# A change to a kernel

A Trainium2 kernel in raw Bass. Each change is traced through the code before it is run; then its result is given, and at the end why.

## The inputs

From the reference program:

~~~python
D_MODEL = 1024
BATCH = 1
SEQ = 512
DEPTH = 1
MIX_WIDTH = D_MODEL
ATT_WIDTH = MIX_WIDTH // 2
ATT_HEAD_DIM = 64
ATT_HEADS = ATT_WIDTH // ATT_HEAD_DIM
ROT_DIM = ATT_HEAD_DIM // 4
ROPE_THETA = 500000.0
MOBA_BLOCK = 256
MOBA_TOPK = 3
Q_CHUNK = 128
MLSTM_WIDTH = MIX_WIDTH - ATT_WIDTH
MLSTM_HEADS = 4
MLSTM_HEAD_DIM = MLSTM_WIDTH // MLSTM_HEADS
MLSTM_CHUNK = 64
CONV_WIDTH = 4
NORM_EPS = 1e-6
IN_SPLITS = (ATT_WIDTH,) * 4 + (MLSTM_WIDTH,) * 5 + (MLSTM_HEADS,) * 2
kernel_name = 'hybrid_moba_mlstm_block'
_drawn_inputs = setup_inputs
def setup_inputs(seed: int = 0) -> dict:
    key = jax.random.key(seed)
    ks = jax.random.split(key, 12)
    f32 = jnp.float32
    nrm = lambda k, shape: jax.random.normal(k, shape, f32)
    in_cols = sum(IN_SPLITS)
    return {
        'x': nrm(ks[0], (BATCH, SEQ, D_MODEL)),
        'pre_norm_g': 1.0 + 0.05 * nrm(ks[1], (DEPTH, D_MODEL)),
        'w_in': nrm(ks[2], (DEPTH, D_MODEL, in_cols)) * D_MODEL ** -0.5,
        'mlstm_i_bias': 0.1 * nrm(ks[3], (DEPTH, MLSTM_HEADS)),
        'mlstm_f_bias': jnp.linspace(3.0, 6.0, MLSTM_HEADS, dtype=f32)[None, :] + 0.01 * nrm(ks[4], (DEPTH, MLSTM_HEADS)),
        'conv_w': nrm(ks[5], (DEPTH, CONV_WIDTH, 2 * MLSTM_WIDTH)) * CONV_WIDTH ** -0.5,
        'conv_b': 0.01 * nrm(ks[6], (DEPTH, 2 * MLSTM_WIDTH)),
        'attn_out_g': 1.0 + 0.05 * nrm(ks[7], (DEPTH, ATT_WIDTH)),
        'mlstm_out_g': 1.0 + 0.05 * nrm(ks[8], (DEPTH, MLSTM_WIDTH)),
        'w_out': nrm(ks[9], (DEPTH, MIX_WIDTH, D_MODEL)) * MIX_WIDTH ** -0.5,
        'post_norm_g': 1.0 + 0.05 * nrm(ks[10], (DEPTH, D_MODEL)),
    }
def setup_inputs(seed=0):
    import zlib
    import numpy as np
    out = dict(_drawn_inputs(seed))
    spreads = {}
    factors = {'mlstm_i_bias': 200.0, 'conv_b': 8.0, 'mlstm_out_g': 12.237, 'attn_out_g': 3.435}
    for name, (base, spread) in spreads.items():
        noise = np.random.default_rng([zlib.crc32(name.encode()), seed]).standard_normal(out[name].shape)
        drawn = base * np.exp(spread * noise) if base else spread * noise
        out[name] = jnp.asarray(drawn.astype(out[name].dtype))
    for name, factor in factors.items():
        out[name] = (out[name] * factor).astype(out[name].dtype)
    return out
~~~

## The kernel

This version passes the check below. Parts that the changes do not touch are left out, as marked.

~~~python
from contextlib import ExitStack
import numpy as np
import concourse.bass as bass
from concourse import mybir
F32 = mybir.dt.float32
F32R = mybir.dt.float32r
ALU = mybir.AluOpType
ACT = mybir.ActivationFunctionType
P = 128
SEQ = 512
D = 1024
NT = SEQ // P
NK = D // P
AW = 512
AH, DH = 8, 64
MH, MD = 4, 128
MV = MD + 2
ROT = DH // 4
# ... lines 19 to 25 left out
AQ, AK, AV, AZ, MQ, MK, MVC, MO, MZ, MG = (AW * i for i in range(10))
SLOTS = [("in", "cols", k, MVC) for k in range(NK)]
for _h, _c in enumerate((AZ, AK, AQ, AV)):
    for _m in (MQ, MK):
        SLOTS += [("in", "heads", k, _m + _h * MD) for k in (0, 4)]
    SLOTS += [("in", "cols", k, _c) for k in range(NK)]
for _c in (MZ, MO):
    SLOTS += [("in", "cols", k, _c) for k in range(NK)]
for _c in range(2):
    SLOTS += [("out", "cols", _r + k, _c * AW) for _r in (4, 0) for k in range(4)]
S_MV, S_AZ, S_AK, S_AQ, S_AV, S_MZ, S_MO, S_OUT = 0, 12, 24, 36, 48, 56, 64, 72
S_Q = (8, 20, 32, 44)
S_QK = S_Q[0]
NSLOT = len(SLOTS)
RAW = 4
RING = 8
AHEAD = 6
X_CHUNKS = ((0, 1), (1, 1), (2, 1), (3, 1), (4, 2), (6, 2))
# ... lines 44 to 49 stand in the diff
def on_pool(n):
    return n >= FIRST_ON_POOL
R_PRE, R_AG, R_MG, R_CB, R_CW, R_BIAS, R_END = 0, 8, 12, 16, 24, 56, 58
F_X = 0
F_E, F_PM, F_ACC, F_COS, F_SIN, F_U, F_END = 0, 1280, 2304, 3328, 3840, 4352, 5384
F_SM, F_P, F_YA, F_Y = 0, 1024, 2048, 3072
R_MV, R_QK, R_P, R_KT, R_V, R_SIZE = 0, 4160, 6208, 8768, 12864, 16960
# ... lines 57 to 60 left out
for _h, _g in enumerate(("az", "ak", "aq", "av")):
# ... lines 62 to 65 left out
UNIT_SLOT.update({("qk", n): S_Q[n // 2] + 2 * (n % 2) + 2 for n in range(2 * MH)})
ST_AT = [S_Q[h] + (10, 8, 8, 8)[h] for h in range(MH)]
PE_ST = {ST_AT[h] + j: (h, j) for h in range(MH) for j in range(NT)}
PE_PV = {ST_AT[h] + NT + t: (h, t) for h in range(MH) for t in range(NT)}
# ... lines 70 to 99 left out
TURN_BANK = 6
TURN_OF = {_turn[1:]: _n for _n, _turn in enumerate(TURNS)}
for _n, _turn in enumerate(TURNS):
# ... lines 103 to 110 left out
OUT_OF = {_out[:2]: _n for _n, _out in enumerate(OUT_ORDER)}
for _i, _c, _at, _sum_at in OUT_ORDER:
    if (_i, _c) == (NT - 1, 1):
# ... lines 114 to 118 left out
        continue
# ... lines 120 to 123 left out
for _i, (_mean, _end) in enumerate(((25, 26), (33, 34), (38, 38), (41, 41))):
# ... lines 125 to 138 left out
def _sharers():
    where, last, now = {}, {0: ("mz", 0), 1: ("mz", 1)}, 1
    for s in range(STEPS):
        for kind, what in [e for e in EVENTS.get(s, ()) if e[0] in ("z_part", "part") and e[1][-1] == 0]:
            if kind == "part" and what[0] == NT - 1:
                continue
# ... lines 145 to 153 left out
def score_at(s):
    return SEQ // 2 * (s % 4 // 2) if s >= FOURS_FROM else 0
def build(nc, x, pre_g, w_in, i_bias, f_bias, conv_w, conv_b, attn_g, mlstm_g, w_out, post_g, rope, out):
    with ExitStack() as ctx:
        def sb(name, shape, dt=F32):
            return ctx.enter_context(nc.sbuf_tensor(name, shape, dt))
        def sem(name):
            return ctx.enter_context(nc.semaphore(name))
        xT_hi = sb("xT_hi", [P, NK, SEQ], F32R)
        xT_lo = sb("xT_lo", [P, NK, SEQ], F32R)
        w_raw = sb("w_raw", [P, RAW, AW])
        w_hi = sb("w_hi", [P, RING, AW], F32R)
        w_lo = sb("w_lo", [P, RING, AW], F32R)
        farena = sb("farena", [P, F_END])
        rarena = sb("rarena", [P, R_SIZE], F32R)
        silu_az = sb("silu_az", [P, NT, AW])
        gy = sb("gy", [P, 2, NT, AW])
        stage = sb("stage", [P, NT, AW])
        rbc = sb("rbc", [P, SEQ])
        gains = sb("gains", [P, AW])
        ones = nc.const_aps.tensor(1.0, [P, 1], mybir.dt.bfloat16)
        ident = sb("ident", [P, P])
        causal = sb("causal", [P, SEQ])
        causalT = sb("causalT", [P, P])
        rope_sb = sb("rope_sb", [P, NT, 2 * ROT])
        prow = sb("prow", [R_AG, P])
        prow2 = sb("prow2", [P, P])
        pcol = sb("pcol", [P, R_END])
# ... lines 182 to 184 left out
        emt = sb("emt", [P, NT, MH])
# ... lines 186 to 211 left out
        bank = [ctx.enter_context(nc.psum_tensor(f"bank{i}", [P, 512], F32)) for i in range(8)]
# ... lines 213 to 222 left out
        x_sb = f_part(F_X, NT, D)
        decay = [f_part(F_E + P_AT[j], SEQ - P * j) for j in range(NT)]
        upad = f_part(F_U, 2, 516)
        cacc = f_part(F_ACC, 2, SEQ)
        pm = f_part(F_PM, 2, SEQ)
        qk_hi = r_part(R_QK, 2, SEQ)
        qk_lo = r_part(R_QK + 2 * SEQ, 2, SEQ)
        mv = r_part(R_MV, NT * MH, 2 * MV)
# ... lines 231 to 235 left out
        bcol = pcol[0:16, R_BIAS:R_END]
        by_dims, whole = stage, gate
        rope_t = [f_part(F_COS, SEQ), f_part(F_SIN, SEQ)]
        rope_flat = f_part(F_SIN, SEQ)[0:2 * ROT, :]
# ... lines 240 to 245 left out
        sm = f_part(F_SM, 2, SEQ)
        prob = f_part(F_P, 2, SEQ)
        ya = f_part(F_YA, 2, AW)
        yb = f_part(F_Y, 2, D)
        quarter = [slice(AW, AW + AW // 2), slice(AW + AW // 2, D)]
        kT_hi = r_part(R_KT, 4, SEQ)
        kT_lo = r_part(R_KT + 4 * SEQ, 4, SEQ)
        v_hl = r_part(R_V, NT * AH, 2 * DH)
        q_hi = r_part(R_QT, 4, SEQ)
        q_lo = r_part(R_QT + 4 * SEQ, 4, SEQ)
        pT = r_part(R_PT, 4, SEQ)
# ... lines 257 to 259 left out
        def out_home(n):
            pairs = r_part(R_OUT, 4, SEQ)
# ... lines 262 to 264 left out
            if n == 2:
                return blocks(wide[:, 0:AW]), blocks(wide[:, AW:])
# ... lines 267 to 269 left out
            if n in (12, 14):
                at = (3 - n // 14) * AH
                return v_hl[:, at:at + 4], v_hl[:, at + 4:at + 8]
            if n == 15:
                return kT_hi[:, :, (NT - 1) * P:], kT_lo[:, :, (NT - 1) * P:]
            return blocks(w_hi[:, n - 4]), blocks(w_lo[:, n - 4])
        kq_dram = nc.dram_tensor("kq_rows", (2, AH, DH, SEQ), F32, kind="Internal").ap()
# ... lines 277 to 282 stand in the diff
        rope_in = sem("rope_in")
        post_in = sem("post_in")
        raw_in = [sem(f"raw_in{r}") for r in range(RAW)]
        w_hi_done = sem("w_hi_done")
        w_lo_done = [sem(f"w_lo_done{q}") for q in range(2)]
        w_used = sem("w_used")
        consts = sem("consts")
        cleared = sem("cleared")
        par_ps = sem("par_ps")
        par_done = sem("par_done")
        xt_ps = sem("xt_ps")
        xt_hi = sem("xt_hi")
        xt_lo = sem("xt_lo")
# ... lines 296 to 305 left out
        par2_in = sem("par2_in")
        par2_clear = sem("par2_clear")
# ... lines 308 to 412 left out
        def store(sp, i):
            t = NT - 1 - i
            for c in range(2):
                cols = slice(c * AW, (c + 1) * AW)
                sp.wait_ge(out_ready, 2 * i + c + 1)
                sp.dma_start(out[0, t * P:(t + 1) * P, cols], xr[i][:, cols]).then_inc(out_done[i], 16)
        @block.sync
        def _(sp):
            x2 = x.rearrange("b s d -> (b s) d")
# ... lines 422 to 427 stand in the diff
                sp.dma_start(kq_dram[w, :, ROT * m:ROT * m + ROT, :], by_dims[:, m, :]).then_inc(kq_out[w], 16)
            def rows_back(w, m):
                sp.wait_ge(kq_out[w], 16 * NT)
                if w:
                    sp.wait_ge(kt_lo, NT)
                sp.dma_start(whole[:, m, :], kq_dram[w, 2 * m:2 * m + 2].rearrange("h d s -> (h d) s"))\
                    .then_inc(kq_moved[w], 16)
# ... lines 435 to 440 stand in the diff
                if kind == "cols":
                    src = w[0, k * P:(k + 1) * P, c:c + AW]
                    dst = w_raw[:, n % RAW, :]
                else:
                    src = w[0, k * P:(k + 4) * P, c:c + MD].rearrange("(k p) c -> p k c", p=P)
                    dst = w_raw[:, n % RAW, :].rearrange("p (k c) -> p k c", k=4)
                sp.dma_start(dst, src).then_inc(raw_in[n % RAW], 16)
                if n == NK - 1:
                    sp.dma_start(wg_raw[:], w_in[0, :, MG:MG + 8].rearrange("(k p) c -> p k c", p=P)).then_inc(wg_in, 16)
                if n == S_QK + 6:
                    sp.wait_ge(ssx_done, NT)
                    sp.dma_start(gains[:], attn_g.to_broadcast([P, AW])).then_inc(gain_in, 16)
# ... lines 453 to 460 left out
                if n == S_AQ + 4:
                    sp.wait_ge(az_gained, NT)
                    sp.dma_start(gains[:], mlstm_g.to_broadcast([P, AW])).then_inc(gain_in, 16)
            sp.wait_ge(v_lo_done, NT)
            sp.dma_start(post, post_g.to_broadcast([P, D])).then_inc(post_in, 16)
            def load_residual(i):
                t = NT - 1 - i
                sp.dma_start(xr[i], x2[t * P:(t + 1) * P, :]).then_inc(xr_in[i], 16)
            sp.wait_ge(ym_gated, NT)
            load_residual(0)
            load_residual(1)
            sp.wait_ge(turn_ps, TURN_OF["ym", NT - 1] + 1)
            load_residual(2)
            load_residual(3)
            store(sp, 0)
            store(sp, 1)
            store(sp, 2)
            sp.wait_ge(out_ready, 2 * NT - 1)
            sp.dma_start(out[0, 0:P, 0:AW], xr[NT - 1][:, 0:AW]).then_inc(out_done[NT - 1], 16)
            sp.wait_ge(out_ready, 2 * NT + 1)
            sp.dma_start(out[0, 0:P, quarter[1]], xr[NT - 1][:, quarter[1]]).then_inc(out_done[NT - 1], 16)
            for i in range(NT):
                sp.wait_ge(out_done[i], 32 + 16 * (i == NT - 1))
        @block.gpsimd
        def _(g):
            def rows_of(p):
                return p.rearrange("o (c p) -> (o c) p", p=P)
            g.memset(ident[:], 0.0).then_inc(cleared, 1)
            g.memset(prow2[:], 0.0).then_inc(par2_clear, 1)
# ... lines 490 to 504 stand in the diff
            g.memset(causalT[:], 0.0).then_inc(cleared, 1)
            g.memset(rows[7], 1.0).then_inc(cleared, 1)
            g.memset(upad[:, :, 0:KCONV - 1], 0.0).then_inc(cleared, 1)
            g.wait_ge(cleared, 5)
            g.memset(mhalf[:], -0.5).then_inc(consts, 1)
            g.wait_ge(ident_done, 1)
            g.affine_select(out=causal[:, SEQ - P:], in_=causal[:, SEQ - P:], compare_op=ALU.is_ge, fill=FAR, base=0,
                            pattern=[[-1, P]], channel_multiplier=1).then_inc(consts, 1)
            g.affine_select(out=causalT[:], in_=causalT[:], compare_op=ALU.is_ge, fill=FAR, base=0,
                            pattern=[[1, P]], channel_multiplier=-1).then_inc(consts, 1)
            g.affine_select(out=rows[7].rearrange("p (t c) -> p t c", t=NT),
                            in_=rows[7].rearrange("p (t c) -> p t c", t=NT), compare_op=ALU.is_ge, fill=0.0,
                            base=3, pattern=[[4, NT], [0, P]], channel_multiplier=-1).then_inc(consts, 1)
# ... lines 518 to 523 stand in the diff
            g.wait_ge(consts, 1)
            g.wait_ge(msx_done, 1)
            rsqrt(rx[:], msx[:]).then_inc(rx_done, 1)
            g.wait_ge(gmax_done, 1)
            g.tensor_tensor(rows[4], rows[1], rows[2], ALU.subtract).then_inc(grows_done, 1)
            g.wait_ge(grows_done, 1)
            g.dma_start(g_dram, rows[4]).then_inc(g_out, 16)
            g.wait_ge(g_out, 16)
            def decay_rows(h):
                if h:
                    g.wait_ge(pm_done, NT * h)
                for j in range(NT):
                    g.dma_start(decay[j], g_dram[4 * j + h:4 * j + h + 1, j * P:].to_broadcast([P, SEQ - j * P]))\
# ... lines 537 to 545 left out
            def cut(n):
# ... lines 547 to 551 left out
                if n < S_OUT:
                    g.tensor_tensor(w_lo[:, n % RING, :], w_raw[:, n % RAW, :], w_hi[:, n % RING, :].bitcast(F32),
                                    ALU.subtract).then_inc(w_lo_done[n % 2], 1)
                else:
                    hi, lo = out_home(n - S_OUT)
                    g.tensor_tensor(lo, blocks(w_raw[:, n % RAW, :]), hi.bitcast(F32),
                                    ALU.subtract).then_inc(w_lo_done[n % 2], 1)
# ... lines 559 to 563 left out
            for q in range(2):
                g.dma_start(rope_t[q], rope_dram[q:q + 1].to_broadcast([AH, ROT, SEQ])).then_inc(rope_spread, 16)
            for t in range(NT):
                g.wait_ge(az_done, t + 1)
                g.wait_ge(gain_in, 16)
                g.tensor_tensor(silu_az[:, t, :], silu_az[:, t, :], gains[:], ALU.mult).then_inc(az_gained, 1)
            for h in range(1, MH):
# ... lines 571 to 574 left out
            for b in range(S_MZ + 2, LAST_SLOT + 1):
                cut(b + AHEAD)
                if b == S_MZ + 3:
                    head_rsqrt(2 * MH - 2)
                if b == S_MZ + 5:
                    head_rsqrt(2 * MH - 1)
            def ym_gain(t):
                g.wait_ge(ym_done, 2 * MH)
                g.wait_ge(gain_in, 32)
                g.tensor_tensor(ym[:, t, :], ym[:, t, :], gains[:], ALU.mult).then_inc(ym_gained, 1)
            def ym_gate(n):
# ... lines 586 to 588 left out
                g.tensor_tensor(gate[:, t, :], gate[:, t, :], ym[:, t, :], ALU.mult).then_inc(gate_done, 1)
            def ya_norm(i):
# ... lines 591 to 593 left out
                g.tensor_tensor(yv, yv, rrec[:, AH * i:AH * i + AH].unsqueeze(2).to_broadcast([P, AH, DH]),
                                ALU.mult).then_inc(ya_done, 1)
# ... lines 596 to 613 left out
        def az_evac(a, t):
            projected(a, "az", t)
            a.wait_ge(ssx_done, NT)
            a.activation(silu_az[:, t, :], bank[t][:], ACT.Silu, scale=rx[:, t:t + 1]).then_inc(az_done, 1)
        def mz_evac(a, t):
# ... lines 619 to 621 left out
            a.activation(gate[:, t, :], bank[t][:], ACT.Tanh, scale=rx_half[:, t:t + 1]).then_inc(mz_done, 1)
        def z_evac(a, n):
# ... lines 624 to 629 left out
            a.activation(tmp[:, n % 2, :], shared("z", n)[:], ACT.Tanh, scale=rx_half[:, t:t + 1]).then_inc(z_done, 1)
        @block.scalar
        def _(a):
            def cut(n):
                if n >= NSLOT:
                    return
                a.wait_ge(raw_in[n % RAW], 16 * (n // RAW + 1))
                if n >= RING:
                    a.wait_ge(w_used, n - RING + 1)
                hi, raw = w_hi[:, n % RING, :], w_raw[:, n % RAW, :]
# ... lines 640 to 653 stand in the diff
            def mv_high(t):
                projected(a, "mv", t)
                a.wait_ge(rx_done, 1)
# ... lines 657 to 664 stand in the diff
                x_hi(k)
                if k >= 6:
                    x_squares(k - 6)
            x_squares(2)
            x_squares(3)
            for n in range(RING, RING + 4):
                cut(n)
            a.wait_ge(gate_ps, 1)
            a.wait_ge(gate_clear, 1)
            a.activation(gate_low_rows, bank[7][P // 2:, :], ACT.Copy).then_inc(gate_split, 1)
# ... lines 675 to 677 left out
            a.activation(rows[0], gate_rows[32:48, :], ACT.Abs, bias=bcol[:, 1:2]).then_inc(absf_done, 1)
            a.wait_ge(absf_done, 1)
            a.activation(rows[1], rows[0], ACT.Exp, scale=-1.0).then_inc(expf_done, 1)
            a.activation(rows[6], gate_rows[0:16, :], ACT.Identity, bias=bcol[:, 0:1]).then_inc(igate_done, 1)
            def decays(h, j):
                a.wait_ge(g_masked, NT * h + j + 1)
                a.activation(decay[j], decay[j], ACT.Exp, bias=aT[:, j, 4 * j + h:4 * j + h + 1])\
                    .then_inc(decay_done, 1)
            def rope_scale():
                a.wait_ge(rope_in, 16)
                a.wait_ge(rx_done, 1)
                for t in range(NT):
                    a.activation(rope_sb[:, t, :], rope_sb[:, t, :], ACT.Copy, scale=rx[:, t:t + 1]).then_inc(rope_scaled, 1)
            def rope_evac():
                a.wait_ge(rope_ps, 1)
                a.activation(rope_flat, bank[6][0:2 * ROT, :], ACT.Copy).then_inc(rope_flat_done, 1)
            def conv_silu(n):
# ... lines 695 to 699 left out
                a.activation(qk_hi[:, n % 2, :], cacc[:, n % 2, :], ACT.Copy).then_inc(qk_hi_done, 1)
            def pm_high(h, j):
                n = h * NT + j
                w = SEQ - P * j
# ... lines 704 to 706 left out
                a.activation(pm_hi[:, P_AT[j]:P_AT[j] + w], pm[:, n % 2, 0:w], ACT.Copy).then_inc(pm_hi_done, 1)
            def k_high(m):
                a.wait_ge(kq_moved[0], 16 * NT)
                a.activation(kT_hi[:, m, :], whole[:, m, :], ACT.Copy).then_inc(kt_hi, 1)
            def v_copy(t):
                projected(a, "av", t)
                a.wait_ge(kq_out[1], 16 * NT)
                a.activation(stage[:, t, :], bank[t][:], ACT.Copy, scale=rx[:, t:t + 1]).then_inc(v_raw, 1)
            def v_high(t):
                a.wait_ge(v_raw, t + 1)
                a.activation(v_hl[:, t * AH:(t + 1) * AH, 0:DH], stage[:, t, :].rearrange("p (h d) -> p h d", h=AH),
                             ACT.Copy).then_inc(v_hi_done, 1)
            def q_high(m):
                a.wait_ge(kq_moved[1], 16 * NT)
                a.wait_ge(mpv_ps, MH * NT)
                a.activation(q_hi[:, m, :], whole[:, m, :], ACT.Copy).then_inc(qt_hi, 1)
            def turn_high(n):
# ... lines 724 to 726 left out
                a.activation(xT_hi[:, k:k + 4, t * P:(t + 1) * P], bank[TURN_BANK][:].rearrange("p (k c) -> p k c", k=4),
                             ACT.Copy).then_inc(turn_hi, 1)
            for b in range(S_QK, LAST_SLOT + 1):
# ... lines 730 to 743 left out
                if b == S_QK + 3:
                    a.wait_ge(gmax_done, 1)
                    a.activation(gate_rows[32:48, :], rows[2], ACT.Copy, scale=-1.0).then_inc(gneg_done, 1)
                if b == ST_AT[0]:
                    a.wait_ge(aT_done, 1)
                    a.activation(emt[:], bank[7][:].rearrange("p (t c) -> p t c", t=NT)[:, :, 32:32 + MH],
                                 ACT.Exp).then_inc(emt_done, 1)
                for h in range(MH):
# ... lines 752 to 770 left out
            def out_cut(n):
                m = n - S_OUT
                a.wait_ge(raw_in[n % RAW], 16 * (n // RAW + 1))
                if m < 2:
                    a.wait_ge(mpv_ps, MH * NT)
# ... lines 776 to 787 left out
                a.activation(out_home(m)[0], blocks(w_raw[:, n % RAW, :]), ACT.Copy).then_inc(w_hi_done, 1)
            squares = {"ya": 0, "y": 0}
            def junk_free():
                a.wait_ge(ym_gained, NT)
                for kind, done in (("ya", ssa_done), ("y", ssy_done)):
                    if squares[kind]:
                        a.wait_ge(done, squares[kind])
            def exp_of(s):
# ... lines 796 to 799 left out
                a.activation(prob[:, s % 2, 0:n], sm[:, s % 2, 0:n], ACT.Exp, scale=-1.0, bias=mx[:, s:s + 1],
                             accum_out=rsum[:, s:s + 1]).then_inc(prob_done, 1)
            def pt_high(u):
# ... lines 803 to 806 left out
                a.activation(pT[:, 2 * (u % 2), 0:n], bank[4 + u % 2][:, 0:n], ACT.Copy).then_inc(pt_hi, 1)
            for s in range(STEPS):
# ... lines 809 to 826 left out
                for kind, what in events:
# ... lines 828 to 842 left out
                    elif kind == "y_q_sq":
# ... lines 844 to 848 left out
                        a.activation(gains[:, 0:AW // 2], bank[(5, 7)[q]][:, 0:AW // 2], ACT.Square,
# ... lines 850 to 855 left out
        def _(v):
# ... lines 857 to 861 left out
            def f32(ap):
                return ap.bitcast(F32)
            def cut(n):
# ... lines 865 to 867 left out
                lo, raw, hi = w_lo[:, n % RING, :], w_raw[:, n % RAW, :], f32(w_hi[:, n % RING, :])
                if by_blocks(n):
                    lo, raw, hi = by_block_order(lo), by_head_order(raw), by_block_order(hi)
                v.tensor_tensor(lo, raw, hi, ALU.subtract).then_inc(w_lo_done[n % 2], 1)
            def mv_low(t):
                v.wait_ge(mv_hi_done, t + 1)
                v.wait_ge(mv_ones, 2)
                v.scalar_tensor_tensor(out=mv[:, t * MH:(t + 1) * MH, MV:MV + MD], in0=bank[t][:].rearrange("p (h d) -> p h d", h=MH),
                                       scalar=rx[:, t:t + 1], in1=f32(mv[:, t * MH:(t + 1) * MH, 0:MD]), op0=ALU.mult,
                                       op1=ALU.subtract).then_inc(mv_lo_done, 1)
            v.wait_ge(par_ps, 1)
# ... lines 879 to 891 stand in the diff
                x_low(k)
            v.wait_ge(wg_in, 16)
            v.wait_ge(wg_clear, 1)
            for q in range(2):
                raw = wg_raw[:, :, 4 * q:4 * q + 4].unsqueeze(2).to_broadcast([P, NK, NT, MH])
                hi = wg[:, :, 32 * q:32 * q + 16].rearrange("p k (j h) -> p k j h", j=NT)
                lo = wg[:, :, 64 + 32 * q:80 + 32 * q].rearrange("p k (j h) -> p k j h", j=NT)
                link(v.tensor_copy(hi, raw))
                v.tensor_tensor(lo, raw, f32(hi), ALU.subtract).then_inc(wg_done, 1)
            v.wait_ge(par2_ps, 1)
            v.tensor_copy(pcol[:, R_AG:], bank[6][:, 0:R_END - R_AG]).then_inc(par_done, 1)
            v.wait_ge(ssx_done, NT)
            v.tensor_scalar(msx[:], ssx[:], 1.0 / D, EPS, ALU.mult, ALU.add).then_inc(msx_done, 1)
            v.wait_ge(rx_done, 1)
            v.tensor_scalar(rx_half[:], rx[:], 0.5, None, ALU.mult).then_inc(rx_half_done, 1)
            v.tensor_scalar(rx_fourth[:], rx[:], 0.25, None, ALU.mult).then_inc(rx_half_done, 1)
# ... lines 908 to 912 left out
            v.wait_ge(par_done, 2)
# ... lines 914 to 916 left out
            v.tensor_tensor(gate_rows, gate_rows, rbc[0:P // 2, :], ALU.mult).then_inc(gate_sb, 1)
# ... lines 918 to 921 left out
            def gate_low():
# ... lines 923 to 927 left out
                link(v.scalar_tensor_tensor(out=rows[1], in0=rows[2], scalar=-1.0, in1=rows[1], op0=ALU.add,
                                            op1=ALU.subtract))
                link(v.tensor_tensor(rows[3], rows[3], rows[1], ALU.add))
            def gate_sums():
                v.wait_ge(ln_done, 1)
                link(v.tensor_tensor(rows[3], rows[3], rows[0], ALU.subtract))
                link(v.tensor_tensor(rows[0], rows[3], rows[7], ALU.mult))
                link(v.tensor_tensor_scan(rows[1], rows[7], rows[0], 0.0, ALU.mult, ALU.add))
            def gate_maxima():
                v.wait_ge(igate_done, 1)
                v.tensor_tensor_scan(rows[2], rows[3], rows[6], 0.0, ALU.add, ALU.max).then_inc(gmax_done, 1)
                v.tensor_tensor(gate_rows[0:16, :], rows[6], rows[1], ALU.subtract).then_inc(gdiff_done, 1)
            def conv_in(n):
# ... lines 941 to 945 left out
                v.tensor_tensor(u[:, KCONV - 1:KCONV - 1 + SEQ], bank[4 + n % 2][:], rbc[:], ALU.mult).then_inc(u_done, 1)
            def conv(n):
                c = n // 2 + MH * (n % 2)
# ... lines 949 to 953 left out
                tap = [pcol[:, R_CW + 8 * j + c:R_CW + 8 * j + c + 1] for j in range(KCONV)]
                link(v.tensor_scalar(acc, u[:, 0:SEQ], tap[0], pcol[:, R_CB + c:R_CB + c + 1], ALU.mult, ALU.add))
                for j in range(1, KCONV):
                    ins = v.scalar_tensor_tensor(out=acc, in0=u[:, j:j + SEQ], scalar=tap[j], in1=acc, op0=ALU.mult,
# ... lines 958 to 962 left out
            def qk_low(n):
                v.wait_ge(qk_hi_done, n + 1)
                v.tensor_tensor(qk_lo[:, n % 2, :], cacc[:, n % 2, :], f32(qk_hi[:, n % 2, :]),
                                ALU.subtract).then_inc(qk_lo_done, 1)
            def weighted(h, j):
                n = h * NT + j
                w = SEQ - P * j
# ... lines 970 to 973 left out
                v.scalar_tensor_tensor(out=pm[:, n % 2, 0:w], in0=bank[6][:, 0:w], scalar=K_SCALE,
                                       in1=decay[j], op0=ALU.mult, op1=ALU.mult).then_inc(pm_done, 1)
            def pm_low(h, j):
                n = h * NT + j
                w = SEQ - P * j
                v.wait_ge(pm_hi_done, n + 1)
                part = (slice(None), slice(P_AT[j], P_AT[j] + w))
                v.tensor_tensor(pm_lo[part], pm[:, n % 2, 0:w], f32(pm_hi[part]), ALU.subtract).then_inc(pm_lo_done, 1)
# ... lines 982 to 988 left out
            def head_stats(n):
# ... lines 990 to 997 left out
                link(v.scalar_tensor_tensor(out=den[:], in0=pv[:, :, MD], scalar=-1.0, in1=emt[:, t0:t0 + 2, h],
                                            op0=ALU.mult, op1=ALU.max))
# ... lines 1000 to 1003 left out
                link(v.tensor_tensor(vs1[:], mva[:, :, 1], iden[:], ALU.mult))
                link(v.tensor_tensor(vs1[:], vs1[:], iden[:], ALU.mult))
                v.tensor_scalar(vs2[:], vs1[:], EPS, None, ALU.add).then_inc(var_done, 1)
                v.wait_ge(rx_half_done, 2)
                link(v.tensor_tensor(iden[:], iden[:], rx_fourth[:, t0:t0 + 2], ALU.mult))
            def head_norm(n):
# ... lines 1010 to 1012 left out
                link(v.tensor_tensor(hsc[:], vr[:], iden[:], ALU.mult))
                for q in range(2):
                    ins = v.tensor_scalar(ym[:, t0 + q, h * MD:(h + 1) * MD], pv[:, q, 0:MD], mva[:, q, 0:1],
                                          hsc[:, q:q + 1], ALU.subtract, ALU.mult)
                ins.then_inc(ym_done, 1)
            def kq_rows(w, m):
# ... lines 1019 to 1022 left out
                if m:
                    v.tensor_tensor(by_dims[:, m, :], bank[m][:], rbc[:], ALU.mult).then_inc(kq_ready, 1)
# ... lines 1025 to 1033 left out
            def k_low(m):
                v.wait_ge(kt_hi, m + 1)
                v.tensor_tensor(kT_lo[:, m, :], whole[:, m, :], f32(kT_hi[:, m, :]), ALU.subtract).then_inc(kt_lo, 1)
            def v_low(t):
                part = v_hl[:, t * AH:(t + 1) * AH]
                v.wait_ge(v_hi_done, t + 1)
                v.tensor_tensor(part[:, :, DH:], stage[:, t, :].rearrange("p (h d) -> p h d", h=AH),
                                f32(part[:, :, 0:DH]), ALU.subtract).then_inc(v_lo_done, 1)
            def q_low(m):
                v.wait_ge(qt_hi, m + 1)
                v.tensor_tensor(q_lo[:, m, :], whole[:, m, :], f32(q_hi[:, m, :]), ALU.subtract).then_inc(qt_lo, 1)
# ... lines 1045 to 1091 left out
            def turn(n):
# ... lines 1093 to 1095 left out
                v.tensor_tensor(xT_lo[part], bank[TURN_BANK][:].rearrange("p (k c) -> p k c", k=4), f32(xT_hi[part]),
                                ALU.subtract).then_inc(turn_lo, 1)
            def mz_gate(t):
                v.wait_ge(mz_done, t + 1)
                v.scalar_tensor_tensor(out=gate[:, t, :], in0=gate[:, t, :], scalar=1.0, in1=bank[t][:], op0=ALU.add,
                                       op1=ALU.mult).then_inc(mz_gated, 1)
            def z_gate(n):
# ... lines 1103 to 1105 left out
                v.scalar_tensor_tensor(out=ym[:, t, :], in0=tmp[:, n % 2, :], scalar=1.0, in1=gate[:, t, :], op0=ALU.add,
                                       op1=ALU.mult).then_inc(ym_gated, 1)
# ... lines 1108 to 1124 left out
            def mask(s):
# ... lines 1126 to 1130 left out
                v.tensor_tensor_reduce(sm[:, s % 2, 0:n], bank[6 + s % 2][:, at:at + n], causal[:, SEQ - n:], -Q_SCALE,
                                       BIG, ALU.add, ALU.min, mx[:, s:s + 1]).then_inc(masked, 1)
            def pt_low(u):
                n = (unit(u)[0] + 1) * P
                v.wait_ge(pt_hi, u + 1)
                v.tensor_tensor(pT[:, 2 * (u % 2) + 1, 0:n], bank[4 + u % 2][:, 0:n], f32(pT[:, 2 * (u % 2), 0:n]),
                                ALU.subtract).then_inc(pt_lo, 1)
            def ya_whole(i):
# ... lines 1139 to 1149 left out
                v.tensor_tensor(yv, yv, rrec[:, AH * i:AH * i + AH].unsqueeze(2).to_broadcast([P, AH, DH]),
                                ALU.mult).then_inc(ya_done, 1)
            def ya_scale(i):
                v.wait_ge(ssa_done, i + 1)
                v.tensor_scalar(msa[:, i:i + 1], ssa[:, i:i + 1], 1.0 / AW, EPS, ALU.mult, ALU.add).then_inc(msa_done, 1)
            def ya_gate(i):
# ... lines 1156 to 1159 left out
                v.scalar_tensor_tensor(out=silu_az[:, t, :], in0=ya[:, i % 2, :], scalar=ra[:, i:i + 1],
                                       in1=silu_az[:, t, :], op0=ALU.mult, op1=ALU.mult).then_inc(ya_gated, 1)
            def y_gain(i, c):
                n, cols = OUT_OF[i, c], slice(c * AW, (c + 1) * AW)
# ... lines 1164 to 1167 left out
                v.tensor_tensor(yb[:, i % 2, cols], shared("y", n)[:], post[:, cols], ALU.mult).then_inc(y_done, 1)
            def y_quarter(q):
                i, cols = NT - 1, quarter[q]
# ... lines 1171 to 1175 left out
                v.tensor_tensor(yb[:, i % 2, cols], bank[(5, 7)[q]][:, 0:AW // 2], post[:, cols],
                                ALU.mult).then_inc(yq_done, 1)
                if q == 0:
                    v.wait_ge(ssy_done, 2 * NT - 1)
                    link(v.tensor_scalar(msy[:, i:i + 1], ssy[:, 2 * i:2 * i + 1], ssq[:, 0:1], 1.0 / D, ALU.add,
                                         ALU.mult))
                    link(v.tensor_scalar(msy[:, i:i + 1], msy[:, i:i + 1], EPS, None, ALU.add))
            def y_mean(i):
                if i == NT - 1:
                    v.wait_ge(ssq_done, 2)
                    v.scalar_tensor_tensor(out=msy[:, i:i + 1], in0=ssq[:, 1:2], scalar=1.0 / D, in1=msy[:, i:i + 1],
                                           op0=ALU.mult, op1=ALU.add).then_inc(msy_done, 1)
                    return
                v.wait_ge(ssy_done, OUT_OF[i, 1] + 1)
                link(v.tensor_scalar(msy[:, i:i + 1], ssy[:, 2 * i:2 * i + 1], ssy[:, 2 * i + 1:2 * i + 2], 1.0 / D,
                                     ALU.add, ALU.mult))
                v.tensor_scalar(msy[:, i:i + 1], msy[:, i:i + 1], EPS, None, ALU.add).then_inc(msy_done, 1)
            def y_out(i, c):
                cols = slice(c * AW, (c + 1) * AW)
# ... lines 1195 to 1199 left out
                for cols in quarter if (i, c) == (NT - 1, 1) else (cols,):
                    v.scalar_tensor_tensor(out=xr[i][:, cols], in0=yb[:, i % 2, cols], scalar=ry[:, i:i + 1],
                                           in1=xr[i][:, cols], op0=ALU.mult, op1=ALU.add).then_inc(out_ready, 1)
# ... lines 1203 to 1239 left out
        def _(pe):
# ... lines 1241 to 1244 left out
            def x_part(k, t):
                cols = slice(t * P, (t + 1) * P)
                return xT_hi[:, k, cols], xT_lo[:, k, cols]
            def w_part(n, cols=slice(0, AW)):
                return w_hi[:, n % RING, cols], w_lo[:, n % RING, cols]
            def keep_busy(n, cols=AW):
                for _ in range(n):
# ... lines 1252 to 1265 stand in the diff
            def by_slot(n, k, nk, part, free):
                low_done(pe, n)
                for t in range(NT):
                    if k == 0:
                        free(t)
                    mm = product(bank[t][:], *part(k, t), *w_part(n), k == 0, k == nk - 1)
# ... lines 1272 to 1281 stand in the diff
                if k >= WIDE_UNTIL:
                    if k + 1 < NK:
# ... lines 1284 to 1303 stand in the diff
                mm.then_inc(gate_ps, 1)
            def parameter_cols():
                pe.wait_ge(par2_in, 96)
                pe.wait_ge(par_done, 1)
# ... lines 1308 to 1314 stand in the diff
            def rope_rows():
                pe.wait_ge(par_done, 2)
                pe.wait_ge(rope_scaled, NT)
                for t in range(NT):
                    mm = pe.transpose(bank[6][0:2 * ROT, t * P:(t + 1) * P], rope_sb[:, t, :], ident[:])
                mm.then_inc(rope_ps, 1)
            def gate_cols():
                pe.wait_ge(gdiff_done, 1)
                pe.wait_ge(gneg_done, 1)
                for t in range(NT):
                    mm = pe.transpose(bank[7][:, t * P:(t + 1) * P], stage[:, 0, t * P:(t + 1) * P], ident[:])
                mm.then_inc(gcol_ps, 1)
            def head_scores(h, j):
# ... lines 1328 to 1335 left out
                src = slice(j * P, (j + 1) * P)
                product(bank[6][:, 0:SEQ - j * P], qk_hi[:, 1, src], qk_lo[:, 1, src],
                        qk_hi[:, 0, j * P:], qk_lo[:, 0, j * P:], True, True).then_inc(st_ps, 1)
            def head_values(h, t):
# ... lines 1340 to 1348 left out
                for j in range(t + 1):
                    w = slice(P_AT[j] + (t - j) * P, P_AT[j] + (t - j + 1) * P)
                    pe.matmul(o[:, 0:2 * MV], pm_hi[:, w], mv[:, j * MH + h, :], start=j == 0, stop=False)
                    mm = pe.matmul(o[:, 0:MV], pm_lo[:, w], mv[:, j * MH + h, 0:MV], start=False, stop=j == t)
                mm.then_inc(mpv_ps, 1)
            def mlstm(b):
                if b in PE_ST:
# ... lines 1356 to 1363 stand in the diff
            rx_rows()
            mv_slot(NK - 1)
            def qk_slot(b, n, first):
# ... lines 1367 to 1373 stand in the diff
                        pe.wait_ge(u_done, n - 1)
                for kk in range(4):
                    k = 4 * (not first) + kk
                    mm = product(bank[4 + n % 2][:], *w_part(b, slice(kk * P, (kk + 1) * P)), xT_hi[:, k, :],
                                 xT_lo[:, k, :], k == 0, k == NK - 1)
                mm.then_inc(w_used, 1)
            def by_block(n, k, free):
                low_done(pe, n)
                for m in range(4):
                    if k == 0:
                        free(m)
                    mm = product(bank[m][:], *w_part(n, slice(m * P, (m + 1) * P)), xT_hi[:, k, :], xT_lo[:, k, :],
                                 k == 0, k == NK - 1)
                    if k == NK - 1 and m < 3:
                        mm.then_inc(proj_ps, 1)
                mm.then_inc(w_used, 1)
# ... lines 1390 to 1413 left out
            def z_part(n, k):
# ... lines 1415 to 1419 left out
                mm = product(shared("z", n)[:], *x_part(k, t), *w_part(slot), k == 0, k == NK - 1)
                if n == NT - 1:
                    mm.then_inc(w_used, 1)
                elif k == NK - 1:
                    mm.then_inc(proj_ps, 1)
            def turn(n):
# ... lines 1426 to 1430 left out
                for k in range(4):
                    mm = pe.transpose(bank[TURN_BANK][:, k * P:(k + 1) * P], src[:, k * P:(k + 1) * P], ident[:])
                mm.then_inc(turn_ps, 1)
            def turned(i, k):
                pe.wait_ge(turn_lo, TURN_OF["ym" if k < 4 else "ya", i] + 1)
            def out_part(i, c, k):
# ... lines 1437 to 1441 left out
                mm = product(blocks(shared("y", n)[:]), *x_part(k, NT - 1 - i), *out_home(slot - S_OUT), k == 0,
                             k == NK - 1)
                if k == NK - 1:
                    mm.then_inc(oa_ps, 1)
            def out_quarter(q, k):
# ... lines 1447 to 1454 left out
                mm = product(blocks(bank[(5, 7)[q]][:])[:, 0:2], *x_part(k, 0), hi[:, 2 * q:2 * q + 2],
                             lo[:, 2 * q:2 * q + 2], k == 0, k == NK - 1)
                if k == NK - 1:
                    mm.then_inc(oaq_ps, 1)
            def pair_scores(s):
# ... lines 1460 to 1463 left out
                if s < 2:
                    pe.wait_ge(num_done, MH * NT)
# ... lines 1466 to 1468 left out
                rows_of = [slice(0, DH), slice(DH, 2 * DH)]
                at = score_at(s)
                for step in range(3):
                    for q, half in enumerate(rows_of):
                        lhs = (q_lo if step == 2 else q_hi)[half, h // 2, t * P:(t + 1) * P]
                        keys_of = kT_lo if step == 1 else kT_hi
                        mm = pe.matmul(bank[6 + q][:, at:at + n], lhs, keys_of[half, h // 2, 0:n], start=step == 0,
                                       stop=step == 2)
                        if step == 2:
                            mm.then_inc(score_ps, 1)
            def turn_y2(u):
# ... lines 1480 to 1483 left out
                pe.transpose(bank[3][:, h % 4 * P:(h % 4 + 1) * P], y2[:, u % 2, :], ident[:]).then_inc(yt_ps, 1)
            def wide_values(u):
# ... lines 1486 to 1490 left out
                for j in range(t + 1):
                    mm = pe.matmul(bank[2][:, 2 * P * (u % 2):2 * P * (u % 2 + 1)], v_hl[:, j * AH + h, :],
                                   pT[:, 2 * (u % 2):2 * (u % 2) + 2, j * P:(j + 1) * P], start=j == 0, stop=j == t)
                mm.then_inc(pv_ps, 1)
            def tile_values(u):
# ... lines 1496 to 1500 left out
                for q in range(2):
                    mm = pe.matmul(bank[2 + h // 4][:, h % 4 * P:(h % 4 + 1) * P], pT[:, 2 * (u % 2) + q, 0:P],
                                   v_hl[:, h, :], start=q == 0, stop=q == 1)
                mm.then_inc(pv_ps, 1)
            for s in range(STEPS):
# ... lines 1506 to 1515 left out
                if 0 <= u < NU:
# ... lines 1517 to 1520 left out
                    else:
                        pe.wait_ge(u_done, 2 * MH)
                    for j in range(t + 1):
                        mm = pe.transpose(bank[4 + u % 2][:, j * P:(j + 1) * P], prob[:, u % 2, j * P:(j + 1) * P],
                                          ident[:])
                    mm.then_inc(pt_ps, 1)
# ... lines 1527 to 1564 left out
~~~

## The check

Each version is built for the chip and then run in the instruction-level simulator with its race detector on. The run must end, and the outputs must be finite and agree with the reference within bounds. A version can fail by a data race, a semaphore race, a deadlock, NaN or inf, wrong values, a read of memory that it has not written, or a refusal by the build. The simulator fills memory that was never written with NaN and refuses most reads of bytes that still belong to an earlier tile.

## Change 1, to the kernel above

~~~diff
--- before.py
+++ after.py
@@ -44,6 +44,9 @@
 X_OF = [c for c, (_k, _n) in enumerate(X_CHUNKS) for _ in range(_n)]
 X_BEFORE = {0: 0, 1: 1, 2: 2, 3: 3, 4: 4, 5: 5}
 WIDE_UNTIL = 4
+HALF_SEQ = SEQ // 2
+def x_parts(k):
+    return k + 2
 FIRST_ON_POOL = S_MO
 def by_blocks(n):
     return S_AK <= n < S_AK + NK or S_AQ <= n < S_AQ + NK
@@ -277,6 +280,7 @@
         rope_dram = nc.dram_tensor("rope_rows", (2, ROT, SEQ), F32, kind="Internal").ap()
         g_dram = nc.dram_tensor("g_rows", (16, SEQ), F32, kind="Internal").ap()
         x_in = [sem(f"x_in{c}") for c in range(len(X_CHUNKS))]
+        x_half_in = sem("x_half_in")
         par_in = sem("par_in")
         wg_in = sem("wg_in")
         wg_clear = sem("wg_clear")
@@ -422,6 +426,12 @@
             def load_x(c):
                 k, n = X_CHUNKS[c]
                 cols = slice(k * P, (k + n) * P)
+                if c == 0:
+                    sp.dma_start(x_sb[:, 0:2, cols], x2[0:HALF_SEQ, cols].rearrange("(t p) d -> p t d", p=P))\
+                        .then_inc(x_in[0], 16)
+                    sp.dma_start(x_sb[:, 2:4, cols], x2[HALF_SEQ:, cols].rearrange("(t p) d -> p t d", p=P))\
+                        .then_inc(x_half_in, 16)
+                    return
                 sp.dma_start(x_sb[:, :, cols], x2[:, cols].rearrange("(t p) d -> p t d", p=P)).then_inc(x_in[c], 16)
             def rows_out(w, m):
                 sp.wait_ge(kq_ready, NT * w + m + 1)
@@ -435,6 +445,8 @@
             for n, (mat, kind, k, c) in enumerate(SLOTS):
                 if n in X_BEFORE:
                     load_x(X_BEFORE[n])
+                if n == 0:
+                    continue
                 if n >= RAW:
                     low_done(sp, n - RAW)
                 w = w_in if mat == "in" else w_out
@@ -490,15 +502,6 @@
             g.wait_ge(cleared, 1)
             g.affine_select(out=ident[:], in_=ident[:], compare_op=ALU.not_equal, fill=1.0, base=0,
                             pattern=[[-1, P]], channel_multiplier=1).then_inc(ident_done, 1)
-            g.wait_ge(par2_clear, 1)
-            g.dma_start(prow2[0:4, :], rows_of(attn_g)).then_inc(par2_in, 16)
-            g.dma_start(prow2[4:8, :], rows_of(mlstm_g)).then_inc(par2_in, 16)
-            g.dma_start(prow2[8:16, :], rows_of(conv_b)).then_inc(par2_in, 16)
-            g.dma_start(prow2[16:48, :], conv_w.rearrange("o j (c p) -> (o j c) p", p=P)).then_inc(par2_in, 16)
-            for q, bias in enumerate((i_bias, f_bias)):
-                row = R_BIAS - R_AG + q
-                g.dma_start(prow2[row:row + 1, :].rearrange("o (j h) -> o j h", h=MH),
-                            bias.unsqueeze(1).to_broadcast([1, P // MH, MH])).then_inc(par2_in, 16)
             g.wait_ge(w_hi_done, 1)
             g.memset(wg[:].bitcast(F32), 0.0).then_inc(wg_clear, 1)
             g.memset(causal[:], 0.0).then_inc(cleared, 1)
@@ -518,6 +521,15 @@
             g.memset(stage[:, 0, :], 0.0).then_inc(gate_clear, 1)
             g.memset(mv[:, :, MD:MV].bitcast(F32), 1.0).then_inc(mv_ones, 1)
             g.memset(mv[:, :, MV + MD:].bitcast(F32), 0.0).then_inc(mv_ones, 1)
+            g.wait_ge(par2_clear, 1)
+            g.dma_start(prow2[0:4, :], rows_of(attn_g)).then_inc(par2_in, 16)
+            g.dma_start(prow2[4:8, :], rows_of(mlstm_g)).then_inc(par2_in, 16)
+            g.dma_start(prow2[8:16, :], rows_of(conv_b)).then_inc(par2_in, 16)
+            g.dma_start(prow2[16:48, :], conv_w.rearrange("o j (c p) -> (o j c) p", p=P)).then_inc(par2_in, 16)
+            for q, bias in enumerate((i_bias, f_bias)):
+                row = R_BIAS - R_AG + q
+                g.dma_start(prow2[row:row + 1, :].rearrange("o (j h) -> o j h", h=MH),
+                            bias.unsqueeze(1).to_broadcast([1, P // MH, MH])).then_inc(par2_in, 16)
             g.dma_start(rope_sb[:], rope.rearrange("(t p) c -> p t c", p=P)).then_inc(rope_in, 16)
             def rsqrt(dst, src):
                 return g.tensor_tensor(dst, src, mhalf[:, 0:src.shape[1]], ALU.pow)
@@ -640,14 +652,21 @@
                 if by_blocks(n):
                     hi, raw = by_block_order(hi), by_head_order(raw)
                 a.activation(hi, raw, ACT.Copy).then_inc(w_hi_done, 1)
+            def x_hi_half(q):
+                half = slice(q * HALF_SEQ, (q + 1) * HALF_SEQ)
+                a.wait_ge(xt_ps, q + 1)
+                a.wait_ge(par_done, 1)
+                a.activation(xT_hi[:, 0, half], bank[4][:, half], ACT.Copy, scale=pcol[:, R_PRE:R_PRE + 1])\
+                    .then_inc(xt_hi, 1)
             def x_hi(k):
-                a.wait_ge(xt_ps, k + 1)
+                a.wait_ge(xt_ps, x_parts(k))
                 a.wait_ge(par_done, 1)
                 a.activation(xT_hi[:, k, :], bank[4 + k % 2][:], ACT.Copy, scale=pcol[:, R_PRE + k:R_PRE + k + 1])\
                     .then_inc(xt_hi, 1)
             def x_squares(t):
                 if t:
                     a.wait_ge(ssx_done, t)
+                a.wait_ge(x_half_in, 16)
                 for c in range(len(X_CHUNKS)):
                     a.wait_ge(x_in[c], 16)
                 a.activation(silu_az[:, 0:2, :].rearrange("p a c -> p (a c)"), x_sb[:, t, :], ACT.Square, accum_out=ssx[:, t:t + 1]).then_inc(ssx_done, 1)
@@ -657,8 +676,10 @@
                 a.activation(mv[:, t * MH:(t + 1) * MH, 0:MD], bank[t][:].rearrange("p (h d) -> p h d", h=MH), ACT.Copy,
                              scale=rx[:, t:t + 1]).then_inc(mv_hi_done, 1)
             a.dma_start(prow[:], pre_g.rearrange("o (c p) -> (o c) p", p=P)).then_inc(par_in, 16)
+            a.dma_start(w_raw[:, 0, :], w_in[0, 0:P, MVC:MVC + AW]).then_inc(raw_in[0], 16)
             a.activation(ssx[:, 0:1], ones, ACT.Copy)
-            x_hi(0)
+            x_hi_half(0)
+            x_hi_half(1)
             a.wait_ge(w_hi_done, 1)
             for k in range(1, NK):
                 cut(k)
@@ -879,13 +900,19 @@
             v.tensor_copy(pcol[:, 0:R_AG], bank[6][:, 0:R_AG]).then_inc(par_done, 1)
             v.wait_ge(par_done, 1)
             def x_low(k):
-                v.wait_ge(xt_hi, k + 1)
+                v.wait_ge(xt_hi, x_parts(k))
                 v.scalar_tensor_tensor(out=xT_lo[:, k, :], in0=bank[4 + k % 2][:],
                                        scalar=pcol[:, R_PRE + k:R_PRE + k + 1], in1=f32(xT_hi[:, k, :]), op0=ALU.mult,
                                        op1=ALU.subtract).then_inc(xt_lo, 1)
+            def x_low_half(q):
+                half = slice(q * HALF_SEQ, (q + 1) * HALF_SEQ)
+                v.wait_ge(xt_hi, q + 1)
+                v.scalar_tensor_tensor(out=xT_lo[:, 0, half], in0=bank[4][:, half], scalar=pcol[:, R_PRE:R_PRE + 1],
+                                       in1=f32(xT_hi[:, 0, half]), op0=ALU.mult, op1=ALU.subtract).then_inc(xt_lo, 1)
             v.wait_ge(raw_in[0], 16)
             v.tensor_copy(w_hi[:, 0, :], w_raw[:, 0, :]).then_inc(w_hi_done, 1)
-            x_low(0)
+            x_low_half(0)
+            x_low_half(1)
             cut(0)
             for k in range(1, NK):
                 cut(k)
@@ -1252,14 +1279,18 @@
                     pe.matmul(bank[7][:, 0:cols], ones.to_broadcast([P, P]), ones.to_broadcast([P, cols]), start=True,
                               stop=True)
             keep_busy(5)
-            keep_busy(1, AW // 2)
             pe.wait_ge(ident_done, 1)
             pe.wait_ge(par_in, 16)
             pe.transpose(bank[6][:, 0:R_AG], prow[:], ident[0:R_AG, 0:R_AG]).then_inc(par_ps, 1)
+            def turn_x_half(q):
+                pe.wait_ge((x_in[0], x_half_in)[q], 16)
+                for t in (2 * q, 2 * q + 1):
+                    mm = pe.transpose(bank[4][:, t * P:(t + 1) * P], x_sb[:, t, 0:P], ident[:])
+                mm.then_inc(xt_ps, 1)
             def turn_x(k):
                 pe.wait_ge(x_in[X_OF[k]], 16)
                 if k >= 2:
-                    pe.wait_ge(xt_lo, k - 1)
+                    pe.wait_ge(xt_lo, x_parts(k - 2))
                 for t in range(NT):
                     mm = pe.transpose(bank[4 + k % 2][:, t * P:(t + 1) * P], x_sb[:, t, k * P:(k + 1) * P], ident[:])
                 mm.then_inc(xt_ps, 1)
@@ -1272,10 +1303,10 @@
                     if k == nk - 1 and t < NT - 1:
                         mm.then_inc(proj_ps, 1)
                 mm.then_inc(w_used, 1)
-            def mv_terms(k, term):
+            def mv_terms(k, term, tiles=range(NT)):
                 (x_hi, x_lo), (wk_hi, wk_lo) = (xT_hi, xT_lo), w_part(k)
                 xs, ws = ((x_hi, wk_hi), (x_lo, wk_hi), (x_hi, wk_lo))[term]
-                for t in range(NT):
+                for t in tiles:
                     mm = pe.matmul(bank[t][:], xs[:, k, t * P:(t + 1) * P], ws, start=k + term == 0, stop=False)
                 return mm
             def mv_slot(k):
@@ -1284,20 +1315,27 @@
                         turn_x(k + 1)
                     if k == NK - 2:
                         parameter_cols()
-                    pe.wait_ge(xt_lo, k + 1)
+                    pe.wait_ge(xt_lo, x_parts(k))
                     by_slot(k, k, NK, x_part, lambda t: None)
                     return
-                pe.wait_ge(xt_hi, k + 1)
                 pe.wait_ge(w_hi_done, k + 1)
-                mv_terms(k, 0)
-                turn_x(k + 1)
-                pe.wait_ge(xt_lo, k + 1)
-                mv_terms(k, 1)
+                if k == 0:
+                    for term, done in ((0, xt_hi), (1, xt_lo)):
+                        for q in range(2):
+                            pe.wait_ge(done, q + 1)
+                            mv_terms(k, term, (2 * q, 2 * q + 1))
+                    turn_x(k + 1)
+                else:
+                    pe.wait_ge(xt_hi, x_parts(k))
+                    mv_terms(k, 0)
+                    turn_x(k + 1)
+                    pe.wait_ge(xt_lo, x_parts(k))
+                    mv_terms(k, 1)
                 low_done(pe, k)
                 mv_terms(k, 2).then_inc(w_used, 1)
             def gate_rows_of():
                 pe.wait_ge(wg_done, 2)
-                pe.wait_ge(xt_lo, NK)
+                pe.wait_ge(xt_lo, x_parts(NK - 1))
                 for k in range(NK):
                     pe.matmul(bank[7][:], wg[:, k, :], xT_hi[:, k, :], start=k == 0, stop=False)
                     mm = pe.matmul(bank[7][:], wg[:, k, :], xT_lo[:, k, :], start=False, stop=k == NK - 1)
@@ -1308,7 +1346,7 @@
                 pe.transpose(bank[6][:, 0:P], prow2[:], ident[:]).then_inc(par2_ps, 1)
             def rx_rows():
                 pe.wait_ge(rx_done, 1)
-                pe.wait_ge(xt_lo, NK)
+                pe.wait_ge(xt_lo, x_parts(NK - 1))
                 for t in range(NT):
                     mm = pe.transpose(bank[5][:, t * P:(t + 1) * P], rx[:, t:t + 1].to_broadcast([P, P]), ident[:])
                 mm.then_inc(rbc_ps, 1)
@@ -1356,8 +1394,9 @@
                     head_scores(*PE_ST[b])
                 if b in PE_PV:
                     head_values(*PE_PV[b])
-            turn_x(0)
-            keep_busy(3)
+            turn_x_half(0)
+            turn_x_half(1)
+            keep_busy(2, AW // 2)
             for k in range(NK - 1):
                 mv_slot(k)
             gate_rows_of()
@@ -1367,7 +1406,7 @@
                 low_done(pe, b)
                 if first:
                     if n == 0:
-                        pe.wait_ge(xt_lo, NK)
+                        pe.wait_ge(xt_lo, x_parts(NK - 1))
                     elif n == 1:
                         pe.wait_ge(rbc_done, 1)
                     else:
~~~

### Trace

1. Hunks, in order.
   - Constants: `HALF_SEQ` = 256, `x_parts(k)` = k+2.
   - New semaphore `x_half_in`.
   - `load_x(0)` becomes two DMAs into `x_sb[:, 0:2, 0:128]` and `x_sb[:, 2:4, 0:128]`.
   - The SP slot loop skips n == 0.
   - The six `prow2` DMAs on gpsimd move down, behind the `mv` memsets.
   - Scalar gains `x_hi_half`, a wait in `x_squares`, and the slot 0 weight DMA into `w_raw[:, 0, :]` with `raw_in[0]`.
   - Vector gains `x_low_half`.
   - PE gains `turn_x_half` (bank 4), split `mv_terms`, shifted `xt_lo` and `xt_hi` thresholds, and changed `keep_busy` counts (bank 7).

2. Input halves. x2[0:256, 0:128] viewed as "(t p) d -> p t d" gives t = 2, shape [128, 2, 128], matching the destination. Rows 256 to 511 go to t = 2, 3. `turn_x_half(0)` waits `x_in[0]` ≥ 16 and reads t = 0, 1; `turn_x_half(1)` waits `x_half_in` ≥ 16 and reads t = 2, 3. Does another reader rely on `x_in[0]` alone? `x_squares` reads whole rows and now waits `x_half_in` as well as all six `x_in`. `turn_x(0)` is no longer called, and `turn_x(1)` waits `x_in[1]`. Each semaphore has one DMA and one full count of 16.

3. Counts. `xt_ps`: two from the halves, then one per `turn_x(1..7)`, total 9. `x_hi(1)` waits 3, `x_hi(4)` waits 6, `x_hi(7)` waits 9: exact. `xt_hi`: two, then one per k, total 9; `x_low(1)` waits 3. `xt_lo`: the same; `turn_x(2)` waits `x_parts(0)` = 2, so both halves of bank 4 have been read before its rewrite; `turn_x(3)` waits 3 for bank 5; `turn_x(7)` waits `x_parts(5)` = 7. `gate_rows_of`, `rx_rows` and the first `qk_slot` wait 9, the final value. A printed old threshold does not remain; waits in omitted lines cannot be judged.

4. Could the first trip deadlock? PE issues both halves and `keep_busy`, then `mv_slot(0)`: `w_hi_done` ≥ 1, `xt_hi` ≥ 1 (tiles 0, 1), `xt_hi` ≥ 2 (tiles 2, 3), `xt_lo` ≥ 1, ≥ 2, then `turn_x(1)`. Vector does par_ps, pcol, `raw_in[0]`, w_hi slot 0, both `x_low_half`, then `cut(0)`. Scalar issues its two DMAs, then both `x_hi_half`, then waits `w_hi_done` ≥ 1. None needs `turn_x(1)` before PE issues it. At k = 1 Scalar waits `xt_ps` ≥ 3, supplied by `turn_x(1)`. At k = 7 `mv_slot(7)` waits `xt_lo` ≥ 9, already met in `rx_rows`. The chain advances.

5. Accumulation at k = 0. `start=k + term == 0` is true only in term 0, once for each of banks 0 to 3, since tiles (0, 1) and (2, 3) cover them once. Term 1 comes afterwards with start false, then term 2 over all four with `w_used`. No bank receives two starts.

6. Slot 0 weight. `SLOTS[0]` is ("in", "cols", 0, MVC), so `w_in[0, 0:P, MVC:MVC + AW]` is the same source, and `w_raw[:, 0, :]` the same destination. The increment of `raw_in[0]` now comes from the ACT queue, while slot 4 comes from SP. Could a wait for 16 be met by slot 4? SP does `low_done(sp, 0)` before slot 4, which needs vector's `cut(0)`; vector passes `raw_in[0]` ≥ 16 before that. So 16 is complete before the second DMA is issued, and scalar's `cut(4)` waits 32. The skip happens after `load_x(0)`, and the printed later tests of n start at n >= `RAW` (4). The body of `low_done` is left out; its use on slot n − RAW is the existing ring discipline.

7. The moved `prow2` DMAs. The memset and `g.wait_ge(par2_clear, 1)` stay before them. Six DMAs give 96, which `parameter_cols` waits for. Does gpsimd now wait on PE before them? Its earlier waits are `cleared`, `ident_done`, `w_hi_done` ≥ 1 (vector's slot 0 copy); none depends on slot 6, where PE calls `parameter_cols`. Bank 6 is rewritten there after `par_done` ≥ 1, following vector's read. No cycle, and no unwritten row beyond those the memset covers.

8. Bank 4 sharing is the real suspicion. Scalar's `x_hi_half(0)` needs only `xt_ps` ≥ 1 and reads columns 0:256 of bank 4; PE's `turn_x_half(1)` waits only `x_half_in` and writes columns 256:512 of it. Nothing orders them. Likewise `x_low_half(0)` on vector (`xt_hi` ≥ 1) and `x_hi_half(1)` on scalar (`xt_ps` ≥ 2) read the same bank unordered. The Trainium skill's PSUM page says any two of these engines in one bank and quadrant at once raise a collision, even on disjoint columns and even for two reads. On silicon this is a hazard.

9. Would the check call it a race? By bytes the accesses are disjoint: 0:256 against 256:512, and each half's reader waits for its own writer. The transposes do not accumulate, so cleared bits in the bank do no harm to values. The printed passing code also splits banks by column: `score_at` alternates 0 and 256 in banks 6 and 7 for successive pairs from `FOURS_FROM` on, and `wide_values` alternates halves of bank 2 by u % 2. Such splits pass here, though their waits are left out. That points to a byte-level check, without proving it; `out_quarter` using banks 5 and 7 leans the other way. This stays open as the main risk.

10. Operands. `x_hi_half` is ACT from PSUM to SBUF with a [128, 1] scale from pcol, guarded by `par_done`. `x_low_half` has a single PSUM tensor input, in1 in SBUF. `ident` is guarded by the earlier `ident_done`. `keep_busy(2, 256)` writes bank 7 with bf16 ones, before `gate_rows_of` starts that bank afresh. Later, decay DMAs over `x_sb` bytes follow `rx_done`, `gmax_done` and `g_out`, which depend on the squares and so on `x_half_in`.

11. Forecast: counts, bytes and waits all agree, with no cycle. The riskiest new access is `turn_x_half(1)` writing bank 4 while scalar reads its first half; in bytes it closes by `a.wait_ge(xt_ps, q + 1)` and disjoint columns, but by bank it is unordered. A bank-level detector would fail it as B; the column-split banks elsewhere make a pass likelier.

Verdict before the run: it passes the check (chance of passing: 66 in 100).

### Result

The version failed with a data race.

~~~text
PsumBankConflict: PSUM bank conflict (core 0): Activation READ(bank4) and the earlier PE WRITE(bank4) both use PSUM bank 4, partitions 0-31, and nothing orders them: the earlier instruction is PE instruction #10 and engine Activation is only synchronized with PE instructions through #8.
Prior Instruction I-2474 :  PE Matmult out=[dt.float32@bank4_set+384:[[512, 128], [1, 128]]] in=[dt.float32@ident_set:[[128, 128], [1, 128]], dt.float32@farena_set+3072:[[5384, 128], [1, 128]]] start_tensor_calc=True stop_tensor_calc=True is_transpose=True tile_size=(128, 128) tile_position=(0, 0)  update:S[xt_ps]++1
Current Instruction I-517 : ACT Activation wait:S[par_done]>=1 out=[dt.float32r@xT_hi_set:[[4096, 128], [1, 256]]] in=[dt.float32@bank4_set:[[512, 128], [1, 256]], 0, dt.float32@pcol_set:[[58, 128], [1, 1]], 0] func=ActivationFunctionType.Copy  update:S[xt_hi]++1
~~~

## Trying a fix

Step 8 found it: `Activation READ(bank4)` at offset 0 is `x_hi_half(0)`, and PE #10 at `bank4_set+384` is the t = 3 transpose of `turn_x_half(1)`. `xt_ps` ≥ 1 covers PE only through #8. The halves need separate banks, which also parts step 8's two reads.

~~~diff
--- before.py
+++ after.py
@@ -657,5 +657,5 @@
                 a.wait_ge(xt_ps, q + 1)
                 a.wait_ge(par_done, 1)
-                a.activation(xT_hi[:, 0, half], bank[4][:, half], ACT.Copy, scale=pcol[:, R_PRE:R_PRE + 1])\
+                a.activation(xT_hi[:, 0, half], bank[4 + q][:, half], ACT.Copy, scale=pcol[:, R_PRE:R_PRE + 1])\
                     .then_inc(xt_hi, 1)
             def x_hi(k):
@@ -908,5 +908,5 @@
                 half = slice(q * HALF_SEQ, (q + 1) * HALF_SEQ)
                 v.wait_ge(xt_hi, q + 1)
-                v.scalar_tensor_tensor(out=xT_lo[:, 0, half], in0=bank[4][:, half], scalar=pcol[:, R_PRE:R_PRE + 1],
+                v.scalar_tensor_tensor(out=xT_lo[:, 0, half], in0=bank[4 + q][:, half], scalar=pcol[:, R_PRE:R_PRE + 1],
                                        in1=f32(xT_hi[:, 0, half]), op0=ALU.mult, op1=ALU.subtract).then_inc(xt_lo, 1)
             v.wait_ge(raw_in[0], 16)
@@ -1286,5 +1286,5 @@
                 pe.wait_ge((x_in[0], x_half_in)[q], 16)
                 for t in (2 * q, 2 * q + 1):
-                    mm = pe.transpose(bank[4][:, t * P:(t + 1) * P], x_sb[:, t, 0:P], ident[:])
+                    mm = pe.transpose(bank[4 + q][:, t * P:(t + 1) * P], x_sb[:, t, 0:P], ident[:])
                 mm.then_inc(xt_ps, 1)
             def turn_x(k):
~~~

Half 0 stays in bank 4 and half 1 moves to bank 5, so each bank passes from PE to Scalar to Vector behind its own counts. Bank 5 is rewritten by `turn_x(1)`, but `mv_slot(0)` waits `xt_hi` ≥ 2 and `xt_lo` ≥ 2 first. `turn_x(2)` waits `xt_lo` ≥ 2 for bank 4. No count changes. What remains is a second fault hidden by the first, in the moved DMAs or in an omitted line with an old threshold. Chance of passing: 83 in 100.

The patched version passed the check.

The pass confirms that separate banks for the two halves satisfy the check; it was not run on a chip. The patch cures the fault by removing the shared bank, and it adds no wait and changes no count. Bank 5's reuse rests on `mv_slot(0)`, where PE waits `xt_hi` and `xt_lo` ≥ 2 before `turn_x(1)`; `turn_x` itself has no guard for k = 1. The second fault that the forecast feared did not show.

## Why change 1 failed

The Trainium skill's PSUM page gives the rule: two engines that access one bank × quadrant at the same time collide, even on disjoint columns. Before the change `turn_x(0)` raised `xt_ps` once, after all four transposes, so `x_hi(0)` followed every write, and `x_low(0)` followed `x_hi(0)` through `xt_hi`. A chip is exposed too: that page measures such overlaps as `PSUM_COLLISION` with wrong read data. This kernel's timing there is not run.

The trace in hindsight. Step 8 found the exact pair and cited the bank rule, then step 9 went wrong: "That points to a byte-level check, without proving it". It inferred the detector's granularity from `score_at` and `wide_values`, whose ordering waits are left out, so column splits there showed nothing about unordered access. The check's text names a data race without saying whether it is judged by byte or by bank, so the bank rule that step 8 had cited was the safer guide. Step 11 repeated the error: it saw that the access is unordered by bank, yet held that "the column-split banks elsewhere make a pass likelier".

Step 8's second pair, `x_low_half(0)` against `x_hi_half(1)`, was also unordered in the failing version; the patched version puts those in banks 4 and 5. Step 3's thresholds hold in the patched version too, since no count moved.

To carry over. When a producer's single completion signal on a PSUM bank is split into parts, check that each early reader is ordered against the producer's remaining writes to that bank in the same 32-partition quadrants, and against other engines' reads there. Disjoint columns do not order them.
